# A change to a kernel

A Trainium2 kernel in raw Bass. Each change is traced through the code before it is run; then its result is given, and at the end why.

## The inputs

From the reference program:

~~~python
D_MODEL = 2048
BATCH = 1
SEQ = 256
DEPTH = 1
CHUNK = 64
N_META = 16
CONV_WIDTH = D_MODEL // 2
CONV_GROUPS = 8
CONV_KERNEL = 31
HEAD_DIM = 128
N_DELTA_HEADS = (D_MODEL // 2) // HEAD_DIM
DELTA_WIDTH = N_DELTA_HEADS * HEAD_DIM
SHORT_CONV = 4
MIX_WIDTH = CONV_WIDTH + DELTA_WIDTH
N_GROUPS = 4
EXPERTS_PER_GROUP = 8
N_EXPERTS = N_GROUPS * EXPERTS_PER_GROUP
TOP_K = 2
D_EXPERT = 512
EPS = 1e-6
IN_COLS = 2 * CONV_WIDTH + 4 * DELTA_WIDTH + 2 * N_DELTA_HEADS
kernel_name = 'hybrid_conformer_deltanet_hmoe'
_drawn_inputs = setup_inputs
def setup_inputs(seed: int = 0) -> dict:
    key = jax.random.key(seed)
    ks = jax.random.split(key, 24)
    f32 = jnp.float32
    def nrm(k, shape, scale):
        return jax.random.normal(k, shape, f32) * scale
    dt = jnp.exp(jax.random.uniform(ks[9], (DEPTH, N_DELTA_HEADS), f32, math.log(1e-3), math.log(1e-1)))
    return {
        'x': nrm(ks[0], (BATCH, SEQ, D_MODEL), 1.0),
        'meta': nrm(ks[1], (N_META, D_MODEL), 1.0),
        'attn_norm': 1.0 + nrm(ks[2], (DEPTH, D_MODEL), 0.02),
        'w_in': nrm(ks[3], (DEPTH, D_MODEL, IN_COLS), D_MODEL ** -0.5),
        'conv_dw_w': nrm(ks[4], (DEPTH, CONV_KERNEL, CONV_WIDTH), CONV_KERNEL ** -0.5),
        'conv_dw_b': nrm(ks[5], (DEPTH, CONV_WIDTH), 0.02),
        'conv_ln_g': 1.0 + nrm(ks[6], (DEPTH, CONV_WIDTH), 0.02),
        'conv_ln_b': nrm(ks[7], (DEPTH, CONV_WIDTH), 0.02),
        'short_conv_w': nrm(ks[8], (DEPTH, SHORT_CONV, 3 * DELTA_WIDTH), SHORT_CONV ** -0.5),
        'a_log': jnp.log(jax.random.uniform(ks[10], (DEPTH, N_DELTA_HEADS), f32, 1.0, 16.0)),
        'dt_bias': dt + jnp.log(-jnp.expm1(-dt)),
        'delta_norm_g': 1.0 + nrm(ks[11], (DEPTH, HEAD_DIM), 0.02),
        'w_out': nrm(ks[12], (DEPTH, MIX_WIDTH, D_MODEL), MIX_WIDTH ** -0.5),
        'ffn_norm': 1.0 + nrm(ks[13], (DEPTH, D_MODEL), 0.02),
        'w_group': nrm(ks[14], (DEPTH, D_MODEL, N_GROUPS), D_MODEL ** -0.5),
        'b_group': nrm(ks[15], (DEPTH, N_GROUPS), 0.01),
        'w_router': nrm(ks[16], (DEPTH, D_MODEL, N_EXPERTS), D_MODEL ** -0.5),
        'b_router': nrm(ks[17], (DEPTH, N_EXPERTS), 0.01),
        'w_gate': nrm(ks[18], (DEPTH, N_EXPERTS, D_MODEL, D_EXPERT), D_MODEL ** -0.5),
        'w_up': nrm(ks[19], (DEPTH, N_EXPERTS, D_MODEL, D_EXPERT), D_MODEL ** -0.5),
        'w_down': nrm(ks[20], (DEPTH, N_EXPERTS, D_EXPERT, D_MODEL), D_EXPERT ** -0.5),
        'final_norm': 1.0 + nrm(ks[21], (D_MODEL,), 0.02),
    }
def setup_inputs(seed=0):
    import zlib
    import numpy as np
    out = dict(_drawn_inputs(seed))
    spreads = {}
    factors = {'attn_norm': 3.403,
     'conv_ln_g': 12.531,
     'conv_ln_b': 24.536,
     'delta_norm_g': 3.714,
     'ffn_norm': 2.875,
     'b_group': 177.141,
     'b_router': 5.294,
     'final_norm': 21.144,
     'conv_dw_b': 3.368}
    for name, (base, spread) in spreads.items():
        noise = np.random.default_rng([zlib.crc32(name.encode()), seed]).standard_normal(out[name].shape)
        drawn = base * np.exp(spread * noise) if base else spread * noise
        out[name] = jnp.asarray(drawn.astype(out[name].dtype))
    for name, factor in factors.items():
        out[name] = (out[name] * factor).astype(out[name].dtype)
    return out
~~~

## The kernel

This version passes the check below. Parts that the changes do not touch are left out, as marked.

~~~python
from contextlib import ExitStack
import concourse.bass as bass
import numpy as np
from concourse import mybir
F32 = mybir.dt.float32
I32 = mybir.dt.int32
U32 = mybir.dt.uint32
ALU = mybir.AluOpType
ACT = mybir.ActivationFunctionType
AX = mybir.AxisListType.X
P = 128
D = 2048
KD = D // P
META = 16
SEQ = 256
TT = SEQ // P
T = META + SEQ
# ... lines 18 to 36 left out
HISTORY = TAPS - 1 - META
C_ID, C_UP, C_LOW, C_SUP, C_ONE, C_I64, C_I32 = 0, 128, 256, 384, 512, 640, 768
C_END = 800
LEVELS = [1, 2, 4, 8, 16, 32, 64]
CHUNKS = [(0, META), (META, P), (META + P, P)]
GROUPS = [(c, hh) for hh in range(2) for c in range(3)]
def shape_constants():
    i, j = np.arange(P)[:, None], np.arange(P)[None, :]
    cst = np.zeros((P, C_END), np.float32)
    cst[:, C_ID:C_ID + P] = i == j
    cst[:, C_UP:C_UP + P] = i <= j
    cst[:, C_LOW:C_LOW + P] = i > j
    cst[:, C_SUP:C_SUP + P] = i < j
    cst[:, C_ONE:C_ONE + P] = 1
    cst[:, C_I64:C_I64 + P] = j % CAP
    cst[:, C_I32:C_I32 + NE] = np.arange(NE)
    masks = np.zeros((P, len(LEVELS), P), np.float32)
    for n, b in enumerate(LEVELS):
        masks[:, n] = (i // (2 * b) == j // (2 * b)) & (i // b % 2 == 1) & (j // b % 2 == 0)
    return cst, masks.reshape(P, -1)
# ... lines 57 to 70 left out
def delta_counts(engine):
    at, n = {}, 0
    for g in GROUPS:
        for e in delta_events(engine, g[0]):
            n += 1
            at[(g, e)] = n
    return at
PE_AT, ACT_AT, DVE_AT, POOL_AT = (delta_counts(e) for e in ("pe", "act", "dve", "pool"))
FIRST_COLUMN = {"a": 0, "b": CW, "c": 2 * CW, "z": 2 * CW + QKV * P}
BLOCKS = [("b", 0), ("a", 0)] + [("c", o + 4 * hh) for hh in range(2) for o in (8, 16, 0)] + \
    [("b", 4), ("a", 4), ("z", 0), ("z", 4)]
def tile_order():
    tiles, b = [], 0
# ... lines 84 to 90 stand in the diff
            b += 1
    return tiles
TILES = tile_order()
LAST_C = [max(n for n, tl in enumerate(TILES) if tl[0] == "c" and tl[1] % 8 // 4 == hh) for hh in range(2)]
C_ORDER = [tl[1] for tl in TILES if tl[0] == "c"]
TILES_THROUGH = [1 + max(n for n, tl in enumerate(TILES) if tl[2] == b) for b in range(len(BLOCKS))]
# ... lines 97 to 103 stand in the diff
    q, half = 0, -1
    for c, hh in GROUPS:
        if hh != half:
            q, half = max(q, 4 * (LAST_C[hh] + 1) + 2), hh
        for event in delta_events("pe", c):
            if q < len(slots):
                slots[q] = True
            q += 1 + PAUSE_AFTER.get(event, 0)
    return [slots[i:i + 4] for i in range(0, len(slots), 4)]
# ... lines 113 to 118 stand in the diff
                  a_log, dt_bias, delta_norm_g, w_out, ffn_norm, w_group, b_group, w_router, b_router,
                  w_gate, w_up, w_down, final_norm, cst_in, masks_in, out):
    with ExitStack() as ctx:
        def sb(name, cols, dt=F32):
            return ctx.enter_context(nc.sbuf_tensor(name, [P, cols], dt))
        def sem(name):
            return ctx.enter_context(nc.semaphore(name))
        ring = sb("ring", SLOTS * SLOT)
        region_h = sb("region_h", 4096)
        region_u = sb("region_u", KD * T)
# ... lines 129 to 131 left out
        cst = sb("cst", C_END)
        masks = sb("masks", len(LEVELS) * P)
        cols = sb("cols", 57 + 96 + 248)
        rows = sb("rows", 4 * P)
        w_ba = sb("w_ba", KD * 16)
        w_rt = sb("w_rt", KD * 36)
        g_ffn_pm = sb("g_ffn_pm", KD)
# ... lines 139 to 141 left out
        small = sb("small", 416)
        rounds_i = sb("rounds_i", 2, I32)
        idx_u = sb("idx_u", 32, U32)
        banks = [ctx.enter_context(nc.psum_tensor(f"bank{i}", [P, BANK], F32))[:, :] for i in range(8)]
# ... lines 146 to 151 left out
        ident, upper, lower = cst[:, C_ID:C_ID + P], cst[:, C_UP:C_UP + P], cst[:, C_LOW:C_LOW + P]
        supper, ones = cst[:, C_SUP:C_SUP + P], cst[:, C_ONE:C_ONE + P]
        mask3 = masks[:, :].rearrange("p (l n) -> p l n", n=P)
        g_attn, g_ffn, g_delta = cols[:, 0:16], cols[:, 16:32], cols[:, 32:33]
        short_w = cols[:, 57:153].rearrange("p (j c) -> p j c", c=QKV)
        dw_w = cols[:, 153:401].rearrange("p (j c) -> p j c", c=8)
        x_in = region_q[:, 0:4096].rearrange("p (t n) -> p t n", t=TT)
        m_in = region_m[0:META, 0:D]
        junk = region_u[:, 0:D]
        uT = region_u[:, 0:KD * T].rearrange("p (k t) -> p k t", t=T)
# ... lines 162 to 164 left out
        def temp(n, base=region_h):
# ... lines 166 to 171 left out
        h_res = region_h[:, :].rearrange("p (t n) -> p t n", t=TT)
        un = region_u[:, 0:4096].rearrange("p (t n) -> p t n", t=TT)
# ... lines 174 to 177 left out
        lgT = rows[0:36, 0:SEQ]
# ... lines 179 to 184 left out
        sel_g = region_m[:, 0:256].rearrange("p (t n) -> p t n", t=TT)
        sel_w = region_m[:, 256:512].rearrange("p (t n) -> p t n", t=TT)
        sel_wT = region_m[:, 512:768]
        fin_rows = rows[0:KD, 2 * P:3 * P]
        junk2 = region_m[:, 768:2816]
        ssq = small[:, 0:3]
        rstd = small[:, 3:6]
        ba_tok = small[:, 8:56].rearrange("p (c n) -> p c n", c=3)
        beta = small[:, 56:80].rearrange("p (c n) -> p c n", c=3)
        gdec = small[:, 80:104].rearrange("p (c n) -> p c n", c=3)
        ta = small[:, 104:128].rearrange("p (c n) -> p c n", c=3)
        tb = small[:, 128:152].rearrange("p (c n) -> p c n", c=3)
        ea = small[:, 152:160]
        egs = small[:, 160:232].rearrange("p (c n) -> p c n", c=3)
        kk, rk, qq, rq = (small[:, 232 + 4 * i:236 + 4 * i] for i in range(4))
# ... lines 200 to 206 stand in the diff
        gi = small[:, 104:120].rearrange("p (t n) -> p t n", t=TT)
        goh = small[:, 120:128].rearrange("p (t n) -> p t n", t=TT)
        gneg = small[:, 128:136].rearrange("p (t n) -> p t n", t=TT)
        gex = small[:, 136:144].rearrange("p (t n) -> p t n", t=TT)
        pg = small[:, 144:146]
        ngm = small[:, 146:148]
        es = small[:, 148:212].rearrange("p (t n) -> p t n", t=TT)
        ev = small[:, 212:228].rearrange("p (t n) -> p t n", t=TT)
        ei = small[:, 228:244].rearrange("p (t n) -> p t n", t=TT)
        dv = small[:, 244:246]
        ex = small[:, 246:248]
        w1 = small[:, 248:250]
        w2 = small[:, 250:252]
        oh1 = small[:, 252:316].rearrange("p (t n) -> p t n", t=TT)
        oh2 = small[:, 316:380].rearrange("p (t n) -> p t n", t=TT)
        cmx = small[:, 380:381]
        rnd = small[:, 381:384]
        ssh = small[:, 384:386]
        rsh = small[:, 386:388]
        idx3 = idx_u[:, :].rearrange("p (a t n) -> p a t n", a=2, t=TT)
        rank3 = masks[:, 0:TT * NE].rearrange("p (t n) -> p t n", t=TT)
        comb3 = masks[:, TT * NE:2 * TT * NE].rearrange("p (t n) -> p t n", t=TT)
        slot_full = [sem(f"slot_full{s}") for s in range(SLOTS)]
        slot_free = [sem(f"slot_free{s}") for s in range(SLOTS)]
# ... lines 231 to 237 stand in the diff
        out_stored = sem("out_stored")
        zeroed = sem("zeroed")
        rstd_ready = sem("rstd_ready")
        extra_full = [sem(f"extra_full{i}") for i in range(4)]
        a_full = [sem(f"a_full{i}") for i in range(2)]
# ... lines 243 to 247 left out
        x_normed = sem("x_normed")
        x_squared = sem("x_squared")
        warm_zeroed = sem("warm_zeroed")
        x_turned = sem("x_turned")
        ut_dve = sem("ut_dve")
        ut_act = sem("ut_act")
        cols_turned = sem("cols_turned")
        cols_ready = sem("cols_ready")
# ... lines 256 to 263 left out
        tile_read0 = sem("tile_read0")
        tile_read1 = sem("tile_read1")
# ... lines 266 to 312 left out
        class Order:
            def __init__(self, eng, s):
                self.eng, self.s, self.n, self.base = eng, s, 0, 0
            def then(self, ins):
                ins.then_inc(self.s, 1)
                self.n += 1
                return ins
            def settle(self):
                self.eng.wait_ge(self.s, self.base + self.n)
        def b4(ap, n=P):
            return ap.unsqueeze(2).to_broadcast([ap.shape[0], 4, n])
        def m4(ap):
            return ap.unsqueeze(1).to_broadcast([ap.shape[0], 4, ap.shape[1]])
        bk = [b_[:, :].rearrange("p (h n) -> p h n", h=4) for b_ in banks]
        lnh = small[:, 388:389]
        ssp = small[:, 392:396]
        ssq4 = small[:, 396:400]
# ... lines 330 to 336 left out
        out_v = out[0].rearrange("(t p) n -> p t n", p=P)
        def read_rounds(eng):
            eng.wait_ge(plan_ready, 1)
            return eng.value_load(rounds_i[0:1, 0:1], min_val=1, max_val=SEQ // CAP)
        @block.sync
# ... lines 342 to 352 stand in the diff
                     (w_rt3[:, :, 0:NG], w_group[0].rearrange("(k p) n -> p k n", p=P)),
                     (w_rt3[:, :, NG:], w_router[0].rearrange("(k p) n -> p k n", p=P)),
# ... lines 355 to 365 stand in the diff
                    if b >= 3 and g < 3:
                        sp.wait_ge(slot_free[s], b // 3)
                    elif b >= 3:
                        sp.wait_ge(tile_done, TILES_THROUGH[b - 3])
                    c0 = FIRST_COLUMN[BLOCKS[b][0]] + P * BLOCKS[b][1]
                    sp.dma_start(slot[s].rearrange("p (k n) -> p k n", k=4),
                                 w_in_v[:, 4 * g:4 * g + 4, c0:c0 + 512]).then_inc(slot_full[s], 16)
            for n, k in enumerate(K_ORDER):
                if n >= SLOTS:
                    if n == KD - 1:
                        sp.wait_ge(conv_tap, 8 * TAPS)
                    else:
                        sp.wait_ge(delta_pe, PE_AT[(GROUPS[-1], "back")])
                    sp.dma_start(w_slots[n], w_out_v[k]).then_inc(extra_full[n - SLOTS], 16)
                    continue
                if n % 4 < 3:
                    sp.wait_ge(slot_free[n], len(BLOCKS) // 3)
                else:
                    sp.wait_ge(tile_done, TILES_THROUGH[len(BLOCKS) - 3 + n // 4])
                sp.dma_start(w_slots[n], w_out_v[k]).then_inc(slot_full[n], 16)
            sp.wait_ge(delta_dve, DVE_AT[(GROUPS[-1], "back")])
            sp.dma_start(h_res, x_v).then_inc(h_loaded, 16)
            def expert_of(view, e, ahead, half):
                return view[ahead + e, half] if isinstance(e, int) else view[ahead:NE, half][e]
            def load_a(e, ahead, u, x_):
                if isinstance(u, int) and u + ahead < 2:
                    for s in (0, 1, 2, 3):
                        sp.wait_ge(slot_free[8 * x_ + s], FREED[8 * x_ + s])
                else:
                    sp.wait_ge(a_free, u + ahead - 1)
                sp.dma_start(half_a[x_][0], expert_of(gate_v, e, ahead, 0)).then_inc(a_full[x_], 16)
                sp.dma_start(half_a[x_][1], expert_of(up_v, e, ahead, 0)).then_inc(a_full[x_], 16)
            def load_b(e, ahead, u):
                if isinstance(u, int) and u + ahead == 0:
                    for s in (4, 5, 6, 7):
                        sp.wait_ge(slot_free[s], FREED[s])
                else:
                    sp.wait_ge(gu_done, u + ahead)
                sp.dma_start(half_b[0], expert_of(gate_v, e, ahead, 1)).then_inc(b_full, 16)
                sp.dma_start(half_b[1], expert_of(up_v, e, ahead, 1)).then_inc(b_full, 16)
            def load_d(e, ahead, u):
                if isinstance(u, int) and u + ahead == 0:
                    sp.wait_ge(out_done, 4 * TT)
                else:
                    sp.wait_ge(down_done, u + ahead)
                for i in (1, 0):
                    sp.dma_start(down_w[i], expert_of(down_v, e, ahead, i)).then_inc(d_full[i], 16)
# ... lines 413 to 432 left out
            with sp.Fori(2, NE - 3, 2) as e:
                stream(e, e)
            last_pair_of(NE - 2)
            rounds = read_rounds(sp)
            with sp.If(rounds > 1):
                with sp.Fori(1, rounds) as r:
# ... lines 439 to 441 left out
                    with sp.Fori(0, NE - 3, 2) as e:
                        stream(e, r * NE + e)
                    last_pair_of(r * NE + NE - 2)
            for i in range(2 * TT):
                sp.wait_ge(fin_dve, i + 1)
                v = slice(D // 2 * (i % 2), D // 2 * (i % 2 + 1))
                sp.dma_start(out_v[:, i // 2, v], un[:, i // 2, v]).then_inc(out_stored, 16)
            sp.wait_ge(out_stored, 16 * 2 * TT)
        @block.tensor
        def _(pe):
            mm, tr = nc.tensor.matmul, nc.tensor.transpose
# ... lines 453 to 476 stand in the diff
                    last = mm(banks[4][0:16, 0:T], w_ba[:, 16 * k:16 * (k + 1)], uT[:, k, :], start=k == 0, stop=k == KD - 1)
                last.then_inc(ba_done, 1)
            def gate_turns():
                pe.wait_ge(ba_copied, 1)
                for c, (t0, m) in enumerate(CHUNKS):
                    last = tr(banks[5][0:m, 16 * c:16 * (c + 1)], baT[:, t0:t0 + m], ident[0:16, 0:16])
                last.then_inc(ba_turned, 1)
            def decay_sums():
                pe.wait_ge(gate_dve, 6)
                for c, (t0, m) in enumerate(CHUNKS):
                    o = 24 * c
                    mm(banks[6][0:m, o:o + 8], upper[0:m, 0:m], gdec[0:m, c, :], start=True, stop=True)
                    mm(banks[6][0:m, o + 8:o + 16], lower[0:m, 0:m], gdec[0:m, c, :], start=True, stop=True)
                    last = mm(banks[6][:, o + 16:o + 24], ones[0:m, :], gdec[0:m, c, :], start=True, stop=True)
                last.then_inc(gsum_done, 1)
            def project(n, b, j, width):
                if n >= 2:
# ... lines 494 to 499 stand in the diff
                                  uT[:, 4 * g + k, T - width:T], start=g == k == 0, stop=g == k == 3)
                    if g == 3:
                        last.then_inc(tile_done, 1)
                    elif j == 3:
                        last.then_inc(slot_free[s], 1)
                    yield
            def delta():
                pe.wait_ge(gexp_ready, 9)
                prev = None
                for g in GROUPS:
# ... lines 510 to 517 left out
                    for j, h in heads:
                        tr(bk[2][0:m, j, :], k_(h), ident)
                        tr(bk[3][0:m, j, :], v_(h), ident)
                        if c:
                            tr(bk[4][0:m, j, :], q_(h), ident)
                        last = mm(bk[5][0:m, j, 0:m], k_(h), k_(h), start=True, stop=True)
# ... lines 524 to 527 left out
                    for j, h in heads:
                        last = mm(bk[6][0:m, j, 0:m], ug[0:m, j, 0:m], lower[0:m, 0:m], start=True, stop=True)
                    if c:
                        mm(banks[7][0:m, :], lower[0:m, 0:m], ug[0:m, :, 0:m], start=True, stop=True)
                        for j, h in heads:
                            last = mm(bk[2][0:m, j, 0:m], k_(h), q_(h), start=True, stop=True)
# ... lines 534 to 536 left out
                    for j, h in heads:
                        last = tr(bk[3][0:m, j, 0:m], lmask[0][0:m, j, 0:m], ident[0:m, 0:m])
                    if c:
                        pe.wait_ge(delta_dve, DVE_AT[(g, "att")])
                        for j, h in heads:
                            mm(bk[5][:, j, :], k_(h), state[:, h, :], start=True, stop=True)
                            last = mm(bk[2][:, j, :], q_(h), state[:, h, :], start=True, stop=True)
                    last.then_inc(delta_pe, 1)
                    yield
                    for v in range(1, n_levels(c)):
                        pe.wait_ge(delta_pool, POOL_AT[(g, f"mask{v}")])
                        pe.wait_ge(delta_dve, DVE_AT[(g, "lvl0" if v == 1 else f"b{v - 1}")])
                        for j, h in heads:
                            last = mm(bk[3][0:m, j, 0:m], lmask[v % 2][0:m, j, 0:m], y_inv[0:m, j, 0:m],
# ... lines 551 to 554 left out
                        for j, h in heads:
                            last = mm(bk[4][0:m, j, 0:m], x_inv[0:m, j, 0:m], scratch[0:m, j, 0:m], start=True, stop=True)
                            if v < n_levels(c) - 1:
                                last = mm(bk[6][0:m, j, 0:m], scratch[0:m, j, 0:m], x_inv[0:m, j, 0:m],
# ... lines 559 to 562 left out
                    for j, h in heads:
                        last = mm(bk[7][0:m, j, :], y_inv[0:m, j, 0:m], r_tok[0:m, j, :], start=True, stop=True)
# ... lines 565 to 568 left out
                    for j, h in heads:
                        if c < 2:
                            last = mm(bk[6][:, j, :], k_tok[0:m, j, :], w_tok[0:m, j, :], start=True, stop=True)
                        if c:
                            last = mm(bk[4][:, j, :], att[0:m, j, 0:m], w_tok[0:m, j, :], start=True, stop=True)
                    last.then_inc(delta_pe, 1)
                    yield
                    if c:
                        pe.wait_ge(delta_dve, DVE_AT[(g, "scale")])
                        for j, h in heads:
                            last = tr(bk[3][:, j, :], o_tok[:, j, :], ident)
                        last.then_inc(delta_pe, 1)
                        yield
                    prev = g
            steps = delta()
            for n, (kind, _, b, j) in enumerate(TILES):
# ... lines 585 to 590 stand in the diff
                    gate_turns()
                if n == 14:
                    decay_sums()
            for _ in steps:
                pass
            def project_out(t, chunks, quarters=range(4)):
                for n_k in chunks:
# ... lines 598 to 604 left out
                    for q in quarters:
                        last = mm(banks[4 * t + q], mixT[:, k, P * t:P * (t + 1)], w_slots[n_k][:, BANK * q:BANK * (q + 1)],
                                  start=n_k == 0, stop=n_k == KD - 1)
                        if n_k == KD - 1:
# ... lines 609 to 612 left out
            def router(t):
                for g in range(4):
# ... lines 615 to 618 left out
                    for k in range(4):
                        last = tr(banks[g % 2][:, P * k:P * (k + 1)], h_res[:, t, P * (4 * g + k):P * (4 * g + k + 1)], ident)
# ... lines 621 to 625 left out
                    for k in range(4):
                        kk_ = 4 * g + k
                        last = mm(banks[2][0:36, P * t:P * (t + 1)], w_rt[:, 36 * kk_:36 * (kk_ + 1)], uTf[g % 2][:, k, :],
                                  start=kk_ == 0, stop=kk_ == KD - 1)
                    last.then_inc(logit_part, 1)
                    yield
                mm(banks[2][0:36, 400:401], ident[:, 0:36], ident[:, 0:1], start=True, stop=True).then_inc(logits_done, 1)
                pe.wait_ge(logits_copied, t + 1)
                tr(banks[3][:, 36 * t:36 * (t + 1)], lgT[:, P * t:P * (t + 1)], ident[0:36, 0:36]).then_inc(logits_turned, 1)
                yield
            for q, tile_read in enumerate((tile_read0, tile_read1)):
# ... lines 637 to 642 left out
            for i in range(4):
                pe.wait_ge(conv_tap, 2 * TAPS * (i + 1))
                mm(banks[4 + i], ones, mixT[:, 2 * i:2 * i + 2, :], start=True, stop=True).then_inc(ln_pe, 1)
            for _ in project_out(0, range(4, SQUARES_AFTER)):
                pass
            for i in range(4):
                pe.wait_ge(ln_act, i + 1)
                mm(banks[4 + i], ones, ln_sq[i], start=True, stop=True).then_inc(ln_pe, 1)
# ... lines 651 to 667 left out
            pe.wait_ge(route_dve, TT)
# ... lines 669 to 673 left out
            mm(ranks[:, 2 * NE:], ones, oh1[:, 1, :], start=False, stop=True).then_inc(ranks_done, 1)
# ... lines 675 to 735 left out
            def scatter(p):
# ... lines 737 to 739 left out
                for i in range(8):
                    if i >= 2:
                        pe.wait_ge(scatter_read, 8 * p + i - 1)
                    mm(banks[7 if i % 2 else 2], sel_wT[:, P * (i // 4):P * (i // 4 + 1)],
# ... lines 744 to 758 left out
            def one_round(r):
                first = isinstance(r, int)
                gather(r * PAIRS)
                if first:
# ... lines 763 to 775 left out
            for k in range(KD):
                c0 = P * (k % 4)
                last = mm(banks[(0, 1, 5, 6)[k // 4]][:, c0:c0 + P], ident[0:KD, k:k + 1].to_broadcast([KD, P]), fin_rows,
# ... lines 779 to 781 left out
        def _(act):
            act_fn = nc.scalar.activation
            own = Order(act, order_act)
            def ln_exp_table():
                act.preload_act_table_set("natural_log_exp_and_others")
            ln_exp_table()
            def rstd_of(i, m):
                own.then(act_fn(lnt[0:m, i:i + 1], ssq[0:m, i:i + 1], ACT.Ln, bias=EPS, scale=1.0 / D))
# ... lines 790 to 817 stand in the diff
                last.then_inc(ut_act, 1)
            def take_raw(n, i):
                act.wait_ge(tile_done, n + 1)
                if i == 0:
                    act.wait_ge(zeroed, 3)
                act_fn(raw[:, C_ORDER[i], SHORT - 1:], banks[n % 2][:, 0:T], ACT.Copy).then_inc(
                    (tile_read0, tile_read1)[n % 2], 1)
# ... lines 825 to 828 left out
            def gate_logits():
# ... lines 830 to 832 left out
                act.wait_ge(later_loaded, 16 * N_LATER)
# ... lines 834 to 836 left out
            def decays():
                act.wait_ge(gsum_done, 1)
                for c, (_, m) in enumerate(CHUNKS):
                    for at, n_ in ((0, m), (8, m), (16, P)):
                        act_fn(egs[0:n_, c, at:at + 8], banks[6][0:n_, 24 * c + at:24 * c + at + 8], ACT.Exp
                               ).then_inc(gexp_ready, 1)
            def delta():
                for g in GROUPS:
# ... lines 845 to 847 left out
                    act_fn(k_tok[0:m], bk[2][0:m], ACT.Copy)
                    act_fn(r_tok[0:m], bk[3][0:m], ACT.Copy)
                    last = act_fn(scratch[0:m], bk[2][0:m], ACT.Square)
                    if c:
                        last = act_fn(x_inv[0:m], bk[4][0:m], ACT.Square)
# ... lines 853 to 855 left out
                    own.then(act_fn(lnt[0:m], kk[0:m], ACT.Ln, bias=EPS))
                    if c:
                        own.then(act_fn(lnq[0:m], qq[0:m], ACT.Ln, bias=EPS))
                    own.settle()
                    own.then(act_fn(rk[0:m], lnt[0:m], ACT.Exp, scale=-0.5))
                    if c:
                        own.then(act_fn(rq[0:m], lnq[0:m], ACT.Exp, scale=-0.5))
                        own.then(act_fn(rq2[0:m], lnq[0:m], ACT.Exp, scale=-1.0))
# ... lines 864 to 869 left out
                    for v in range(1, n_levels(c)):
                        act.wait_ge(delta_pe, PE_AT[(g, f"a{v}")])
                        act_fn(scratch[0:m, :, 0:m], bk[3][0:m, :, 0:m], ACT.Copy).then_inc(delta_act, 1)
# ... lines 873 to 875 left out
                    act_fn(w_tok[0:m], bk[7][0:m], ACT.Copy).then_inc(delta_act, 1)
# ... lines 877 to 893 left out
            for n, (kind, j, _, _) in enumerate(TILES):
# ... lines 895 to 908 left out
                elif kind == "b":
                    gate(n, kind, m_gate).then_inc((tile_read0, tile_read1)[n % 2], 1)
# ... lines 911 to 917 left out
            for i in range(4):
                act.wait_ge(ln_dve, i + 1)
                act_fn(ln_sq[i], mixT[:, 2 * i:2 * i + 2, :], ACT.Square).then_inc(ln_act, 1)
# ... lines 921 to 930 left out
            for t in range(TT):
# ... lines 932 to 942 left out
                act_fn(lgT[:, P * t:P * (t + 1)], banks[2][0:36, P * t:P * (t + 1)], ACT.Copy).then_inc(logits_copied, 1)
# ... lines 944 to 957 left out
            def take_weights(p):
                act.wait_ge(selw_turned, p + 1)
                act_fn(sel_wT, banks[7][:, 0:SEQ], ACT.Copy).then_inc(selw_ready, 1)
            def take_y(u, x_):
                act.wait_ge(down_done, u + 1)
                for v in range(2):
                    c0 = 1024 * v + BANK
                    last = act_fn(ypair[CAP * x_:CAP * (x_ + 1), c0:c0 + BANK], banks[4][CAP * v:CAP * (v + 1), :], ACT.Copy)
# ... lines 966 to 992 left out
            for t in range(TT):
                for q in range(4):
                    act.wait_ge(scatter_read, first_added + 4 * t + q)
                    v = slice(BANK * q, BANK * (q + 1))
                    own.then(act_fn(junk2[:, v], h_res[:, t, v], ACT.Square, accum_out=ssp[:, q:q + 1]))
                own.settle()
                own.then(act_fn(ssq4, ssp, ACT.Copy, accum_out=ssh[:, t:t + 1]))
                own.settle()
                own.then(act_fn(lnh, ssh[:, t:t + 1], ACT.Ln, bias=EPS, scale=1.0 / D))
                own.settle()
                act_fn(rsh[:, t:t + 1], lnh, ACT.Exp, scale=-0.5).then_inc(fin_act, 1)
        @block.vector
        def _(dve):
            tt, ts, stt = dve.tensor_tensor, dve.tensor_scalar, dve.scalar_tensor_tensor
            own = Order(dve, order_dve)
# ... lines 1008 to 1034 stand in the diff
                dve.wait_ge(later_loaded, 16 * N_LATER)
                dve.tensor_copy(ba_tok[0:META, 0, :], banks[5][0:META, 0:16])
                step(dve.tensor_copy(ba_tok[:, 1:3, :], banks[5][:, 16:48].rearrange("p (c n) -> p c n", c=2)))
                dtb3 = dt_b[:, :].unsqueeze(1).to_broadcast([P, 3, NH])
                tt(tb[:, :, :], ba_tok[:, :, NH:], dtb3, ALU.add).then_inc(gate_dve, 1)
                dve.wait_ge(gate_dve, 1)
                stt(out=ta[:, :, :], in0=tb[:, :, :], scalar=-1.0, in1=tb[:, :, :], op0=ALU.mult, op1=ALU.max)
                ts(gdec[:, :, :], tb[:, :, :], 0.0, None, ALU.max).then_inc(gate_dve, 1)
                dve.wait_ge(gate_act, 4)
                tt(gdec[:, :, :], gdec[:, :, :], ta[:, :, :], ALU.add).then_inc(gate_dve, 1)
                dve.wait_ge(gate_dve, 3)
                stt(out=gdec[:, :, :], in0=gdec[:, :, :], scalar=-1.0, in1=ea.unsqueeze(1).to_broadcast([P, 3, NH]),
                    op0=ALU.mult, op1=ALU.mult).then_inc(gate_dve, 1)
                ts(beta[:, :, :], beta[:, :, :], 1.0, None, ALU.add).then_inc(gate_dve, 1)
                dve.wait_ge(gate_dve, 5)
                dve.reciprocal(beta[:, :, :], beta[:, :, :]).then_inc(gate_dve, 1)
            def short_conv(n, i):
                ch = C_ORDER[i]
                acc = conv_acc[:, T * (i % 2):T * (i % 2 + 1)]
                dve.wait_ge((tile_read0, tile_read1)[n % 2], n // 2 + 1)
                if i >= 2:
                    dve.wait_ge(silu_done, i - 1)
                step(ts(acc, raw[:, ch, 0:T], short_w[:, 0, ch:ch + 1], None, ALU.mult))
                for j in range(1, SHORT):
                    ins = stt(out=acc, in0=raw[:, ch, j:j + T], scalar=short_w[:, j, ch:ch + 1], in1=acc,
# ... lines 1060 to 1064 left out
            def delta():
                dve.wait_ge(gexp_ready, 9)
                for g in GROUPS:
# ... lines 1068 to 1072 left out
                    tt(ug[0:m, :, 0:m], m4(upper[0:m, 0:m]), b4(gdec[0:m, c, hs4], m), ALU.mult)
# ... lines 1074 to 1080 left out
                    own.then(tt(decay[0:m, :, 0:m], decay[0:m, :, 0:m], bk[5][0:m, :, 0:m], ALU.mult))
                    own.then(tt(coef_b[0:m], beta[0:m, c, hs4], rk[0:m], ALU.mult))
                    if c:
                        tt(coef_a[0:m], e_up, rk[0:m], ALU.mult)
                    own.settle()
                    step(tt(coef_s[0:m], coef_b[0:m], rk[0:m], ALU.mult))
                    tt(decay[0:m, :, 0:m], decay[0:m, :, 0:m], b4(coef_s[0:m], m), ALU.mult).then_inc(delta_dve, 1)
                    if c:
                        dve.wait_ge(delta_act, ACT_AT[(g, "att")])
                        tt(att[0:m, :, 0:m], att[0:m, :, 0:m], bk[2][0:m, :, 0:m], ALU.mult).then_inc(delta_dve, 1)
# ... lines 1091 to 1099 left out
                    tt(r_tok[0:m], r_tok[0:m], b4(coef_b[0:m]), ALU.mult).then_inc(delta_dve, 1)
# ... lines 1101 to 1111 left out
                    if c:
# ... lines 1113 to 1118 left out
                        else:
                            dve.wait_ge(delta_pool, POOL_AT[(g, "fade")])
                            tt(state[:, hs4], state[:, hs4], bk[6], ALU.add).then_inc(delta_dve, 1)
                        dve.wait_ge(delta_act, ACT_AT[(g, "norm")])
                        step(stt(out=coef_o, in0=ro, scalar=HD ** -0.5, in1=rq, op0=ALU.mult, op1=ALU.mult))
                        tt(o_tok, o_tok, b4(coef_o), ALU.mult).then_inc(delta_dve, 1)
# ... lines 1125 to 1127 left out
                        z4 = mixT[:, 8 + 4 * hh:12 + 4 * hh, t0 - META:t0 - META + P]
                        if n_z:
                            last = stt(out=z4[:, 0:n_z], in0=bk[3][:, 0:n_z], scalar=g_delta, in1=z4[:, 0:n_z],
                                       op0=ALU.mult, op1=ALU.mult)
                        if n_z < 4:
                            last = ts(z4[:, n_z:], bk[3][:, n_z:], g_delta, None, ALU.mult)
# ... lines 1134 to 1139 left out
            def conv():
                for j0 in range(0, 8, 2):
                    for tap in range(TAPS):
                        for j in (j0, j0 + 1):
# ... lines 1144 to 1147 left out
                            stt(out=acc, in0=glu[:, j, tap:tap + SEQ], scalar=dw_w[:, tap, j:j + 1],
                                in1=acc if tap else cols[:, 33 + j:34 + j].to_broadcast([P, SEQ]),
# ... lines 1150 to 1160 left out
                    count -= 1
            def gate(n, kind, j, m):
                nonlocal n_gated, n_silu_z
                width = SEQ if kind == "z" else T
                e = gate_e[:, T * (m % 2):T * (m % 2) + width]
# ... lines 1166 to 1172 stand in the diff
                if kind == "a":
                    step(tt(glu[:, j, HISTORY:], banks[n % 2][:, 0:T], e, ALU.mult))
                    n_gated = j + 1
                else:
                    step(tt(e, banks[n % 2][:, 0:SEQ], e, ALU.mult))
                    for c in (1, 2):
                        v, ec = mixT[:, 8 + j, P * (c - 1):P * c], e[:, P * (c - 1):P * c]
                        g = (c, j // 4)
                        if g in back_done:
                            dve.wait_ge(delta_dve, DVE_AT[(g, "back")])
                            own.then(tt(v, v, ec, ALU.mult))
                        else:
                            own.then(dve.tensor_copy(v, ec))
                    own.settle()
                    n_silu_z += 1
                dve.sem_inc((tile_read0, tile_read1)[n % 2], 1)
                dve.sem_inc(gated, 1)
# ... lines 1190 to 1195 stand in the diff
                            next(steps, None)
                        some_taps(TAPS_BETWEEN)
                else:
                    some_taps(TAPS_BEFORE)
                if kind == "c":
# ... lines 1201 to 1213 left out
            for i in range(4):
                pr = mixT[:, 2 * i:2 * i + 2, :]
                dve.wait_ge(ln_pe, i + 1)
                stt(out=pr, in0=banks[4 + i][:, :].rearrange("p (c n) -> p c n", c=2), scalar=-1.0 / P, in1=pr,
                    op0=ALU.mult, op1=ALU.add).then_inc(ln_dve, 1)
            for i in range(4):
                pr = mixT[:, 2 * i:2 * i + 2, :]
                dve.wait_ge(ln_act, 5 + i)
                step(tt(pr, pr, ln_sq[i], ALU.mult))
                for j in (2 * i, 2 * i + 1):
                    last = ts(mixT[:, j, :], mixT[:, j, :], cols[:, 41 + j:42 + j], cols[:, 49 + j:50 + j], ALU.mult, ALU.add)
                last.then_inc(ln_dve, 1)
            i4 = cst[:, C_I32:C_I32 + NG]
            i32 = cst[:, C_I32:C_I32 + NE]
            def route(t):
                dve.wait_ge(logits_turned, t + 1)
                own.then(dve.memset(g8[:, t, NG:], -NEG))
                step(stt(out=logit[:, t, :], in0=banks[3][:, 36 * t:36 * (t + 1)], scalar=rsh[:, t:t + 1], in1=bias36[:, :],
# ... lines 1232 to 1234 left out
                ts(ngm[:, t:t + 1], gm8[:, t, 0:1], -1.0, None, ALU.mult).then_inc(route_first, 1)
                step(dve.max_index(out=idx3[:, 0, t, :], in_max=gm8[:, t, :], in_values=g8[:, t, :]))
                step(dve.tensor_copy(gi[:, t, :], idx3[:, 0, t, :]))
                step(ts(goh[:, t, :], i4, gi[:, t, 0:1], None, ALU.is_equal))
                e_g = es[:, t, :].rearrange("p (g n) -> p g n", g=NG)
                l_g = logit[:, t, NG:].rearrange("p (g n) -> p g n", g=NG)
                own.then(ts(gneg[:, t, :], goh[:, t, :], NEG, -NEG, ALU.mult, ALU.add))
                step(tt(e_g, l_g, goh[:, t, :].unsqueeze(2).to_broadcast([P, NG, EPG]), ALU.mult))
                step(tt(e_g, e_g, gneg[:, t, :].unsqueeze(2).to_broadcast([P, NG, EPG]), ALU.add))
                step(dve.max(out=ev[:, t, :], in_=es[:, t, :]))
                tt(dv[:, t:t + 1], ev[:, t, 1:2], ev[:, t, 0:1], ALU.subtract).then_inc(route_second, 1)
# ... lines 1246 to 1250 left out
                tt(oh1[:, t, :], oh1[:, t, :], rank3[:, t, 0:NE], ALU.add).then_inc(route_dve, 1)
# ... lines 1252 to 1262 left out
            for t in range(TT):
                lag = (4, 1)[t]
                for i_q in range(4 + lag):
                    if i_q < 4:
                        dve.wait_ge(out_done, 4 * t + i_q + 1)
                        v = h_res[:, t, BANK * i_q:BANK * (i_q + 1)]
                        tt(v, v, banks[4 * t + i_q][:, :], ALU.add).then_inc(h_ready, 1)
                    if i_q >= lag:
# ... lines 1271 to 1275 left out
                        tt(uTf[g % 2], bk[g % 2], b4(g_ffn[:, 4 * g:4 * g + 4]), ALU.mult).then_inc(utf_ready, 1)
# ... lines 1277 to 1281 left out
            dve.wait_ge(route_dve, TT)
# ... lines 1283 to 1310 left out
            def gated_hidden(u, x_):
# ... lines 1312 to 1314 left out
                tt(hid[CAP:P, :], hs[CAP:P, :], banks[x_][CAP:P, :], ALU.mult).then_inc(hid_ready, 1)
# ... lines 1316 to 1321 left out
            def add_scattered(p):
                for i in range(8):
                    dve.wait_ge(scatter_done, 8 * p + i + 1)
                    v = h_res[:, i // 4, BANK * (i % 4):BANK * (i % 4 + 1)]
                    tt(v, v, banks[7 if i % 2 else 2][:, :], ALU.add).then_inc(scatter_read, 1)
# ... lines 1327 to 1369 left out
        def _(pool):
            pool.memset(region_h[:, 0:P + BANK], 0.0).then_inc(warm_zeroed, 1)
            pool.memset(glu[:, :, 0:HISTORY], 0.0).then_inc(zeroed, 1)
            pool.memset(ba_tok[:, :, :], 0.0).then_inc(zeroed, 1)
            pool.wait_ge(x_turned, 2 * 4 + 1)
# ... lines 1375 to 1401 left out
            pool.wait_ge(later_loaded, 16 * N_LATER)
# ... lines 1403 to 1408 left out
def kernel(**inputs):
# ... lines 1410 to 1417 left out
    for name, a in named:
        arrays[f"in_{name}_dram"] = a
        args.append(nc.dram_tensor(f"in_{name}_dram", a.shape, _mybir.dt.from_np(a.dtype), kind="ExternalInput").ap())
    args.append(nc.dram_tensor("out_0_dram", (1, SEQ, D), F32, kind="ExternalOutput").ap())
# ... lines 1422 to 1424 left out
~~~

## The check

Each version is built for the chip and then run in the instruction-level simulator with its race detector on. The run must end, and the outputs must be finite and agree with the reference within bounds. A version can fail by a data race, a semaphore race, a deadlock, NaN or inf, wrong values, a read of memory that it has not written, or a refusal by the build. The simulator fills memory that was never written with NaN and refuses most reads of bytes that still belong to an earlier tile.

## Change 1, to the kernel above

~~~diff
--- before.py
+++ after.py
@@ -84,7 +84,7 @@
     while b < len(BLOCKS):
         kind, first = BLOCKS[b]
         if kind == "b":
-            tiles += [(k, first + j, b + i, j) for j in range(4) for i, k in enumerate("ba")]
+            tiles += [(k, first + j, b + i, j) for two in ((0, 1), (2, 3)) for i, k in enumerate("ba") for j in two]
             b += 2
         else:
             tiles += [(kind, first + j, b, j) for j in range(4)]
@@ -97,7 +97,7 @@
 K_ORDER = list(range(8, 16)) + list(range(8))
 FREED = [1 if s % 4 == 3 else len(BLOCKS) // 3 + 1 for s in range(SLOTS)]
 SLOT_USES = len(BLOCKS) // 3 + 1
-N_PARAMS, N_LATER = 10, 9
+N_FIRST, N_ROWS, N_LATER = 7, 3, 10
 PAUSE_AFTER = {"turn": 1, "apply": 1}
 def step_slots():
     slots = [False] * (4 * len(TILES))
@@ -113,6 +113,7 @@
 STEP_SLOTS = step_slots()
 SQUARES_AFTER = 7
 WARM = 6
+UT_BY_DVE, UT_BY_ACT = (0, 1, 2, 4, 6), (3, 5, 7)
 TAPS_BEFORE = 11
 TAPS_BETWEEN = 2
 def hybrid_kernel(nc, x, meta, attn_norm, w_in, conv_dw_w, conv_dw_b, conv_ln_g, conv_ln_b, short_conv_w,
@@ -200,7 +201,6 @@
         coef_s, coef_a, coef_b, coef_o = (small[:, 248 + 4 * i:252 + 4 * i] for i in range(4))
         oo, ro, rq2, lnt = (small[:, 264 + 4 * i:268 + 4 * i] for i in range(4))
         lnq = small[:, 280:284]
-        diag = small[0:META, 400:416]
         logit = small[:, 0:72].rearrange("p (t n) -> p t n", t=TT)
         g8 = small[:, 72:88].rearrange("p (t n) -> p t n", t=TT)
         gm8 = small[:, 88:104].rearrange("p (t n) -> p t n", t=TT)
@@ -231,7 +231,8 @@
         x_loaded0 = sem("x_loaded0")
         x_loaded1 = sem("x_loaded1")
         meta_loaded = sem("meta_loaded")
-        params_loaded = sem("params_loaded")
+        first_loaded = sem("first_loaded")
+        rows_loaded = sem("rows_loaded")
         later_loaded = sem("later_loaded")
         h_loaded = sem("h_loaded")
         fin_loaded = sem("fin_loaded")
@@ -342,11 +343,11 @@
         def _(sp):
             sp.dma_start(x_in[:, 0, :], x_v[:, 0, :]).then_inc(x_loaded0, 16)
             sp.dma_start(x_in[:, 1, :], x_v[:, 1, :]).then_inc(x_loaded1, 16)
-            sp.dma_start(m_in, meta).then_inc(meta_loaded, 16)
             w_rt3 = w_rt[:, :].rearrange("p (k n) -> p k n", k=KD)
             c_ba = FIRST_COLUMN["z"] + NH * P
             later = [(w_ba[:, :].rearrange("p (k n) -> p k n", k=KD),
                       w_in[0, :, c_ba:c_ba + 2 * NH].rearrange("(k p) n -> p k n", p=P)),
+                     (cst[:, C_UP:], cst_in[:, C_UP:]),
                      (dt_b[:, :], dt_bias[0, :].partition_broadcast(P)),
                      (alog_b[:, :], a_log[0, :].partition_broadcast(P)),
                      (masks[:, :], masks_in),
@@ -355,11 +356,17 @@
                      (bias36[:, 0:NG], b_group[0, :].partition_broadcast(P)),
                      (bias36[:, NG:], b_router[0, :].partition_broadcast(P)),
                      (g_ffn_pm[:, :], ffn_norm[0].rearrange("(p k) -> p k", k=KD))]
+            dw = conv_dw_w[0].rearrange("j (c n) -> (j c) n", n=P)
             for b in range(len(BLOCKS)):
+                if b == 2:
+                    sp.dma_start(rows[0:96, P:2 * P], short_conv_w[0].rearrange("j (c n) -> (j c) n", n=P)
+                                 ).then_inc(rows_loaded, 16)
+                    for i in range(2):
+                        sp.dma_start(rows[0:124, P * (2 + i):P * (3 + i)], dw[124 * i:124 * (i + 1), :]).then_inc(rows_loaded, 16)
                 if b == 3:
                     for dst, src in later:
                         sp.dma_start(dst, src).then_inc(later_loaded, 16)
-                    sp.wait_ge(cols_turned, 1)
+                    sp.wait_ge(cols_turned, 2)
                     sp.dma_start(fin_rows, final_norm.rearrange("(r n) -> r n", n=P)).then_inc(fin_loaded, 16)
                 for g in range(4):
                     s = 4 * (b % 3) + g
@@ -453,24 +460,25 @@
             pe.wait_ge(warm_zeroed, 1)
             for _ in range(WARM):
                 mm(banks[7], region_h[:, 0:P], region_h[:, P:P + BANK], start=True, stop=True)
-            pe.wait_ge(params_loaded, 16 * N_PARAMS)
-            for i, (n, at) in enumerate(((57, 0), (96, 57), (124, 153), (124, 277))):
-                last = tr(banks[7][:, at:at + n], rows[0:n, P * i:P * (i + 1)], ident[0:n, 0:n])
-            last.then_inc(cols_turned, 1)
+            pe.wait_ge(first_loaded, 16 * N_FIRST)
+            tr(banks[7][:, 0:57], rows[0:57, 0:P], ident[0:57, 0:57]).then_inc(cols_turned, 1)
+            pe.wait_ge(x_normed, 1)
+            for k in range(KD):
+                last = tr(banks[6][:, META * k:META * (k + 1)], m_in[:, P * k:P * (k + 1)], ident[0:META, 0:META])
+            last.then_inc(x_turned, 1)
             for i in range(2 * 4):
                 t, g = i // 4, i % 4
-                pe.wait_ge(x_normed, t + 1)
+                pe.wait_ge(x_normed, 2 + 2 * t + g // 2)
                 if i >= 6:
-                    pe.wait_ge((ut_dve, ut_act)[i % 2], (i - 6) // 2 + 1)
+                    pe.wait_ge(ut_dve, 2 + UT_BY_DVE.index(i - 6))
                 for k in range(4):
                     last = tr(bk[i % 6][:, k, :], x_in[:, t, P * (4 * g + k):P * (4 * g + k + 1)], ident)
                 last.then_inc(x_turned, 1)
-            pe.wait_ge(x_normed, 3)
-            for k in range(KD):
-                last = mm(banks[6][:, META * k:META * (k + 1)], m_in[:, P * k:P * (k + 1)], diag, start=True, stop=True)
-            last.then_inc(x_turned, 1)
-            pe.wait_ge(ut_act, 4)
-            pe.wait_ge(ut_dve, 5)
+            def turn_rows():
+                pe.wait_ge(rows_loaded, 16 * N_ROWS)
+                for i, (n, at) in enumerate(((96, 57), (124, 153), (124, 277))):
+                    last = tr(banks[7][:, at:at + n], rows[0:n, P * (i + 1):P * (i + 2)], ident[0:n, 0:n])
+                last.then_inc(cols_turned, 1)
             def gate_products():
                 pe.wait_ge(later_loaded, 16 * N_LATER)
                 for k in range(KD):
@@ -494,6 +502,12 @@
                     pe.wait_ge((tile_read0, tile_read1)[n % 2], n // 2)
                 for g in range(4):
                     s = 4 * (b % 3) + g
+                    if n == 0:
+                        for i in (g, 4 + g):
+                            if i in UT_BY_DVE:
+                                pe.wait_ge(ut_dve, 2 + UT_BY_DVE.index(i))
+                            else:
+                                pe.wait_ge(ut_act, 1 + UT_BY_ACT.index(i))
                     pe.wait_ge(slot_full[s], 16 * (b // 3 + 1))
                     for k in range(4):
                         last = mm(banks[n % 2][:, 0:width], slot[s][:, 512 * k + P * j:512 * k + P * (j + 1)],
@@ -585,6 +599,8 @@
                 for quarter, _ in enumerate(project(n, b, j, SEQ if kind == "z" else T)):
                     if STEP_SLOTS[n][quarter]:
                         next(steps, None)
+                if n == 2:
+                    turn_rows()
                 if n == 10:
                     gate_products()
                 if n == 11:
@@ -790,28 +806,25 @@
                 own.settle()
                 act_fn(rstd[0:m, i:i + 1], lnt[0:m, i:i + 1], ACT.Exp, scale=-0.5).then_inc(rstd_ready, 1)
             rows_of = ((attn_norm, 0), (ffn_norm, 16), (delta_norm_g, 32), (conv_dw_b, 33), (conv_ln_g, 41), (conv_ln_b, 49))
-            loads = [(cst[:, :], cst_in)]
-            loads += [(rows[r:r + a.shape[1] // P, 0:P], a[0].rearrange("(r n) -> r n", n=P)) for a, r in rows_of]
-            loads.append((rows[0:96, P:2 * P], short_conv_w[0].rearrange("j (c n) -> (j c) n", n=P)))
-            dw = conv_dw_w[0].rearrange("j (c n) -> (j c) n", n=P)
-            loads += [(rows[0:124, P * (2 + i):P * (3 + i)], dw[124 * i:124 * (i + 1), :]) for i in range(2)]
-            assert len(loads) == N_PARAMS
-            for dst, src in loads:
-                act.dma_start(dst, src).then_inc(params_loaded, 16)
+            loads = [(m_in, meta, meta_loaded), (ident, cst_in[:, 0:P], first_loaded)]
+            loads += [(rows[r:r + a.shape[1] // P, 0:P], a[0].rearrange("(r n) -> r n", n=P), first_loaded) for a, r in rows_of]
+            assert len(loads) == 1 + N_FIRST
+            for dst, src, loaded in loads:
+                act.dma_start(dst, src).then_inc(loaded, 16)
+            act.wait_ge(x_squared, 1)
+            rstd_of(0, META)
             act.wait_ge(x_loaded0, 16)
             own.then(act_fn(junk, x_in[:, 0, :], ACT.Square, accum_out=ssq[:, 1:2]))
             own.settle()
             rstd_of(1, P)
-            act.wait_ge(x_squared, 1)
+            act.wait_ge(x_loaded1, 16)
+            own.then(act_fn(region_h[:, D:], x_in[:, 1, :], ACT.Square, accum_out=ssq[:, 2:3]))
+            own.settle()
             rstd_of(2, P)
-            act.wait_ge(meta_loaded, 16)
-            own.then(act_fn(junk[0:META], m_in, ACT.Square, accum_out=ssq[0:META, 0:1]))
-            own.settle()
-            rstd_of(0, META)
             act.wait_ge(cols_ready, 1)
-            for i in range(1, 2 * 4, 2):
+            for i in UT_BY_ACT:
                 t, g = i // 4, i % 4
-                act.wait_ge(x_turned, i + 1)
+                act.wait_ge(x_turned, 2 + i)
                 for k in range(4):
                     last = act_fn(uT[:, 4 * g + k, META + P * t:META + P * (t + 1)], bk[i % 6][:, k, :], ACT.Copy,
                                   scale=g_attn[:, 4 * g + k:4 * g + k + 1])
@@ -1008,27 +1021,38 @@
             def step(ins):
                 own.then(ins)
                 own.settle()
-            dve.wait_ge(x_loaded1, 16)
-            stt(out=region_h[:, 2048:4096], in0=x_in[:, 1, :], scalar=1.0, in1=x_in[:, 1, :], op0=ALU.mult, op1=ALU.mult,
-                accum_out=ssq[:, 2:3]).then_inc(x_squared, 1)
-            for t in range(TT):
-                dve.wait_ge(rstd_ready, t + 1)
-                ts(x_in[:, t, :], x_in[:, t, :], rstd[:, t + 1:t + 2], None, ALU.mult).then_inc(x_normed, 1)
+            dve.wait_ge(meta_loaded, 16)
+            stt(out=region_h[0:META, D:], in0=m_in, scalar=1.0, in1=m_in, op0=ALU.mult, op1=ALU.mult,
+                accum_out=ssq[0:META, 0:1]).then_inc(x_squared, 1)
             dve.wait_ge(cols_turned, 1)
-            dve.tensor_copy(cols[:, 0:57], banks[7][:, 0:57])
-            dve.tensor_copy(cols[:, 57:153], banks[7][:, 57:153])
-            dve.tensor_copy(cols[:, 153:401], banks[7][:, 153:401]).then_inc(cols_ready, 1)
-            dve.wait_ge(rstd_ready, 3)
-            ts(diag, ident[0:META, 0:META], rstd[0:META, 0:1], None, ALU.mult).then_inc(x_normed, 1)
-            dve.wait_ge(cols_ready, 1)
-            for i in range(0, 2 * 4, 2):
+            dve.tensor_copy(cols[:, 0:57], banks[7][:, 0:57]).then_inc(cols_ready, 1)
+            dve.wait_ge(rstd_ready, 1)
+            ts(m_in, m_in, rstd[0:META, 0:1], None, ALU.mult).then_inc(x_normed, 1)
+            def normalise(t):
+                dve.wait_ge(rstd_ready, 2 + t)
+                for half in range(2):
+                    v = x_in[:, t, D // 2 * half:D // 2 * (half + 1)]
+                    ts(v, v, rstd[:, t + 1:t + 2], None, ALU.mult).then_inc(x_normed, 1)
+            def take_x(i):
                 t, g = i // 4, i % 4
-                dve.wait_ge(x_turned, i + 1)
+                dve.wait_ge(x_turned, 2 + i)
                 tt(uT[:, 4 * g:4 * g + 4, META + P * t:META + P * (t + 1)], bk[i % 6], b4(g_attn[:, 4 * g:4 * g + 4]), ALU.mult
                    ).then_inc(ut_dve, 1)
-            dve.wait_ge(x_turned, 2 * 4 + 1)
+            normalise(0)
+            dve.wait_ge(cols_ready, 1)
+            dve.wait_ge(x_turned, 1)
             tt(uT[:, :, 0:META], banks[6][:, 0:KD * META].rearrange("p (k n) -> p k n", n=META),
                g_attn.unsqueeze(2).to_broadcast([P, KD, META]), ALU.mult).then_inc(ut_dve, 1)
+            take_x(0)
+            take_x(1)
+            normalise(1)
+            for i in UT_BY_DVE[2:]:
+                take_x(i)
+            def take_rows():
+                dve.wait_ge(cols_turned, 2)
+                dve.tensor_copy(cols[:, 57:153], banks[7][:, 57:153])
+                dve.tensor_copy(cols[:, 153:401], banks[7][:, 153:401]).then_inc(cols_ready, 1)
+                dve.wait_ge(cols_ready, 2)
             def gates():
                 dve.wait_ge(ba_turned, 1)
                 dve.wait_ge(zeroed, 3)
@@ -1166,7 +1190,7 @@
                 if kind == "z":
                     dve.wait_ge(gate_exp, j + 1)
                 else:
-                    dve.wait_ge((tile_read0, tile_read1)[(n - 1) % 2], (n - 1) // 2 + 1)
+                    dve.wait_ge((tile_read0, tile_read1)[n % 2], n // 2)
                     dve.wait_ge(tile_done, n + 1)
                 step(ts(e, e, 1.0, None, ALU.add))
                 step(dve.reciprocal(e, e))
@@ -1190,6 +1214,8 @@
             steps = delta()
             i_c = m_gate = 0
             for n, (kind, j, _, _) in enumerate(TILES):
+                if n == 3:
+                    take_rows()
                 if n > LAST_C[0]:
                     for due in STEP_SLOTS[n]:
                         if due:
~~~

### Trace

1. The hunks in order.
   - `tile_order` emits b,b,a,a instead of b,a,b,a.
   - Constants: `N_PARAMS` splits into `N_FIRST`=7 and `N_ROWS`=3, and `N_LATER` becomes 10.
   - New tuples `UT_BY_DVE`=(0,1,2,4,6) and `UT_BY_ACT`=(3,5,7).
   - `diag` is dropped from `small`.
   - `params_loaded` becomes `first_loaded` and `rows_loaded`.
   - SP: the meta load leaves. `cst[:, C_UP:]` joins `later`, row loads go in at b == 2, and the wait before `fin_rows` becomes `cols_turned` 2.
   - PE: meta is transposed first into bank 6, `x_normed`/`x_turned` counts change, `turn_rows` (bank 7) becomes deferred, and the two waits before projection are removed.
   - `project`: for n == 0, waits on `ut_dve`/`ut_act` per g.
   - The PE tile loop calls `turn_rows` after n == 2.
   - ACT: new loads, the order meta, t0, t1 for rstd, and the `UT_BY_ACT` loop.
   - DVE: meta square, halved normalisation, `take_x`, `take_rows`.
   - DVE gate: the wait becomes `tile_read[n % 2]` ≥ n // 2. `take_rows()` runs at n == 3.

2. Tile order. The first tiles are b0, b1, a0, a1, b2, b3, a2, a3 at n = 0..7. The gate at n = 2 waits for `tile_read0` ≥ 1, which only tile 0 can give, since tile 2's increment comes from DVE itself. At n = 3 it waits for `tile_read1` ≥ 1, tile 1. At n = 6 it waits for `tile_read0` ≥ 3, tiles 0, 2, 4. PE's wait for n ≥ 2 is the same count, so tile n-2 has left the bank. The `gate_e` half goes by m % 2: b0 and b1 would fill the two halves before a0 and a1 read them. ACT's guard on reuse is in left-out lines; nothing printed conflicts.

3. Slot release. `elif j == 3` still fires at the last tile of each block (n = 5 for b, n = 7 for a), and `TILES_THROUGH` is computed from the list. SP at b == 3 blocks on `cols_turned` 2, which needs PE past n == 2 and the rows loads. Blocks 0, 1 and 2 and the rows were all queued earlier, so there is no cycle.

4. Counts of loads. `first_loaded`: ident plus six rows is 7. `rows_loaded`: the short conv plus two dw loads is 3. `later`: w_ba, cst, dt_b, alog_b, masks, two w_rt, two bias36 and g_ffn_pm make 10. All agree with the constants.

5. Is `cst[:, C_UP:]` read before it lands? `decay_sums` reads `upper` and `ones`; PE passed `later_loaded, 16 * N_LATER` in `gate_products` at n == 10, ahead of n == 14. DVE passes the same wait in `gates`, and `delta` follows `gexp_ready` 9. Covered in the printed lines; Pool's part is left out apart from its own `later_loaded` wait.

6. Start-up chain. DVE squares meta (`x_squared` 1), ACT computes `rstd_of(0, META)` (`rstd_ready` 1), and DVE scales `m_in` (`x_normed` 1). PE turns it (`x_turned` 1). `normalise(0)` gives `x_normed` 2, 3 and `normalise(1)` gives 4, 5; PE asks 2 + 2t + g // 2, that is 2,2,3,3,4,4,5,5. `take_x(i)` and ACT ask `x_turned` 2 + i, matching the meta increment plus i + 1. `normalise(1)` follows `take_x(1)`, needing only transposes of t = 0, so no cycle. DVE's and ACT's writes to `region_h[:, D:]` are ordered by `act.wait_ge(x_squared, 1)`.

7. PSUM reuse among the transposes. Each i writes `bk[i % 6]`: i = 0..5 go to banks 0..5, i = 6 to bank 0, i = 7 to bank 1. For i = 6 PE waits `ut_dve` ≥ 2 + index(0) = 2. DVE's increments run: meta 1, i=0 2, i=1 3, i=2 4, i=4 5, i=6 6. So i = 6 waits for the read of bank 0 by i = 0, and i = 7 waits for 3, the read of bank 1 by i = 1. Both hold.

8. The removed block. `pe.wait_ge(ut_act, 4)` and `pe.wait_ge(ut_dve, 5)` made every evacuation finish before the first projection. What replaces them is inside `if n == 0:`, over i in (g, 4 + g):
   - g = 0: i = 0 and 4, `ut_dve` ≥ 2 and ≥ 5.
   - g = 1: i = 1 is `ut_dve` ≥ 3; i = 5 is `ut_act` ≥ 2.
   - g = 2: i = 2 is `ut_dve` ≥ 4; i = 6 is `ut_dve` ≥ 6.
   - g = 3: i = 3 and 7, `ut_act` ≥ 1 and ≥ 3.
   As a guard on reads of `uT` this is complete: each g reads chunks 4g..4g+3, and the meta columns come at count 1.

9. Does it also guard the output bank? Tile 0 writes `banks[n % 2]`, bank 0, starting at g = 0. Bank 0 last held the transpose i = 6, which `take_x(6)` reads on DVE. At g = 0 PE has asked only `ut_dve` ≥ 5, met by `take_x(4)`. The increment to 6 is asked for only at g = 2. So the matmuls of g = 0 and g = 1, the first of them with `start=g == k == 0`, may write bank 0 columns 0:272 while DVE still reads columns 0:512 there.

10. Could another line order them? The `tile_read` wait applies only for n >= 2. `slot_full[0]` and `slot_full[1]` are DMA completions that do not follow DVE. At g = 1, `ut_act` ≥ 2 is ACT finishing i = 5, not linked to `take_x(6)`. On PE, the i = 7 transposes wait only `x_normed` 5 and `ut_dve` 3. `take_x(6)` itself waits for `x_turned` 8, reached before tile 0, so it becomes runnable in the same window. Nothing orders the write after the read. The Trainium skill's PSUM page says a TensorE write and a VectorE read of one bank and quadrant at once are not arbitrated but raise a collision error, and such readers mostly get wrong data.

11. Bank 1 by contrast: tile 1 comes after tile 0's g = 3, which waited `ut_act` ≥ 3, the read by i = 7. Safe.

12. Remaining places. `take_rows` reads bank 7 after `cols_turned` 2. In the printed loop `some_taps` stands before the kind tests and `take_rows` at the top of n == 3; the left-out conv guard decides exact first use of `dw_w`, so no fault is claimed there. `fin_rows` overwrites rows columns 256:384 only after `cols_turned` 2. `cols_ready` 2 is DVE's own count.

13. Weighing. Counts and start-up waits close. The one fault is bank 0: the per-g waits protect `uT` but not the bank still holding i = 6. No semaphore path exists on any schedule; corrupted `uT` would be a later consequence. The forecast is a data race between PE's first projection matmuls and DVE's `take_x(6)`.

Verdict before the run: it fails with a data race (chance of passing: 5 in 100).

### Result

The version failed with a data race.

~~~text
PsumBankConflict: PSUM bank conflict (core 0): DVE READ(bank0) and the earlier PE WRITE(bank0) both use PSUM bank 0, partitions 0-31, and nothing orders them: the earlier instruction is PE instruction #59 and engine DVE is only synchronized with PE instructions through #51.
Prior Instruction I-480 :  PE Matmult out=[dt.float32@bank0_set:[[512, 128], [1, 272]]] in=[dt.float32@region_u_set+816:[[4352, 128], [1, 272]], dt.float32@ring_set+1536:[[24576, 128], [1, 128]]] start_tensor_calc=False stop_tensor_calc=False tile_size=(128, 128) tile_position=(0, 0) 
Current Instruction I-4669 : DVE TensorTensor wait:S[x_turned]>=8 out=[dt.float32@region_u_set+2320:[[4352, 128], [272, 4], [1, 128]]] in=[dt.float32@bank0_set:[[512, 128], [1, 512]], dt.float32@cols_set+8:[[401, 128], [1, 4], [0, 128]]] op=AluOpType.mult  update:S[ut_dve]++1
~~~

## Trying a fix

Step 9 already found it: PE #59 (I-480) is tile 0's `banks[n % 2]` write, and I-4669, waiting `x_turned` 8, is `take_x(6)` reading bank 0. PE is synchronized short of `ut_dve` 6. Giving i = 6 another free bank keeps the early projection start.

~~~diff
--- before.py
+++ after.py
@@ -473,5 +473,5 @@
                     pe.wait_ge(ut_dve, 2 + UT_BY_DVE.index(i - 6))
                 for k in range(4):
-                    last = tr(bk[i % 6][:, k, :], x_in[:, t, P * (4 * g + k):P * (4 * g + k + 1)], ident)
+                    last = tr(bk[i][:, k, :], x_in[:, t, P * (4 * g + k):P * (4 * g + k + 1)], ident)
                 last.then_inc(x_turned, 1)
             def turn_rows():
@@ -827,5 +827,5 @@
                 act.wait_ge(x_turned, 2 + i)
                 for k in range(4):
-                    last = act_fn(uT[:, 4 * g + k, META + P * t:META + P * (t + 1)], bk[i % 6][:, k, :], ACT.Copy,
+                    last = act_fn(uT[:, 4 * g + k, META + P * t:META + P * (t + 1)], bk[i][:, k, :], ACT.Copy,
                                   scale=g_attn[:, 4 * g + k:4 * g + k + 1])
                 last.then_inc(ut_act, 1)
@@ -1037,5 +1037,5 @@
                 t, g = i // 4, i % 4
                 dve.wait_ge(x_turned, 2 + i)
-                tt(uT[:, 4 * g:4 * g + 4, META + P * t:META + P * (t + 1)], bk[i % 6], b4(g_attn[:, 4 * g:4 * g + 4]), ALU.mult
+                tt(uT[:, 4 * g:4 * g + 4, META + P * t:META + P * (t + 1)], bk[i], b4(g_attn[:, 4 * g:4 * g + 4]), ALU.mult
                    ).then_inc(ut_dve, 1)
             normalise(0)
~~~

Banks 0 and 1 then hold only i = 0 and 1, whose reads end by `ut_dve` 2 and 3, before tiles 0 and 1 write. The kept waits for i = 6 and 7 follow DVE's reads of banks 6 and 7. Before `turn_rows` reuses bank 7, tile 0 waits `ut_act` 3. No count changes. The remaining risk is a fault in the reordered gates or left-out guards that the first one hid; success is likely. Chance of passing: 85 in 100.

The patched version passed the check.

The pass confirms that no unordered pair on bank 0 is left in the simulator; the patched version was not run on a chip. It cures the fault: `bk[i]` moves the transpose i = 6 off bank 0, which tile 0 writes, and adds no wait. The transpose i = 0 stays in bank 0, and tile 0 already waits past its read, `ut_dve` 2. The early projection start stays. The kept `ut_dve` waits 2 and 3 exceed what banks 6 and 7 need, count 1. Bank 1 shows no fault before or after.

## Why change 1 failed

Any two engines on one PSUM bank and quadrant need an order between them, whichever bytes they touch. The Trainium skill's PSUM page gives this rule, and the message enforces it. Before the change, `pe.wait_ge(ut_act, 4)` and `pe.wait_ge(ut_dve, 5)` ordered every start-up read before the first projection. A chip could be harmed if the two accesses overlap in time, since colliding readers mostly get wrong data.

The trace in hindsight. The forecast was right. Steps 8 to 10 decided it: the per-g waits were listed as a guard on `uT`, then tested as a guard on bank 0, where g = 0 asks `ut_dve` 5 and 6 is needed. Step 11's clearance of bank 1 recounts correctly. Step 2's `gate_e` reuse, step 5's Pool part and step 12's first use of `dw_w` rested on left-out lines. The message does not settle them, but the patched version keeps that code and passed the check.

To carry over. When a blanket wait before a phase is split into waits tied to the input chunks, check that the new waits also cover each PSUM bank that the phase writes: another engine's accesses to that bank from the phase before must be ordered ahead of the first write.
